# A change to a kernel

A Trainium2 kernel in raw Bass. Each change is traced through the code before it is run; then its result is given, and at the end why.

## The inputs

From the reference program:

~~~python
D_MODEL = 2048
BATCH = 1
SEQ = 512
DEPTH = 1
HEAD_DIM = 64
N_Q_HEADS = 16
N_KV_HEADS = 2
GROUP = N_Q_HEADS // N_KV_HEADS
WINDOW = 128
BLOCK = 128
ROT_DIM = HEAD_DIM // 4
ROPE_THETA = 500000.0
Q_W = N_Q_HEADS * HEAD_DIM
KV_W = N_KV_HEADS * HEAD_DIM
SSM_W = D_MODEL // 2
SSM_GC = 16
SSM_G = SSM_W // SSM_GC
SSM_P = 64
D_FF = 4 * D_MODEL
MIX_W = Q_W + SSM_W
IN_W = Q_W + 2 * KV_W + SSM_W + 2 * D_MODEL
EPS = 1e-6
kernel_name = "hybrid_swa_sink_s5_gated_block"
_drawn_inputs = setup_inputs
def setup_inputs(seed: int = 0) -> dict:
    key = jax.random.key(seed)
    ks = jax.random.split(key, 24)
    f32 = jnp.float32
    nrm = lambda k, shp, s: jax.random.normal(k, shp, f32) * s
    x = jax.random.normal(ks[0], (BATCH, SEQ, D_MODEL), f32)
    gain = lambda k: 1.0 + nrm(k, (DEPTH, D_MODEL), 0.02)
    n_idx = jnp.arange(SSM_P, dtype=f32)
    lam_re = -0.5 + nrm(ks[9], (DEPTH, SSM_G, SSM_P), 0.01)
    lam_im = jnp.pi * n_idx[None, None, :] + nrm(ks[10], (DEPTH, SSM_G, SSM_P), 0.01)
    log_dt = jax.random.uniform(ks[11], (DEPTH, SSM_G), f32, math.log(1e-3), math.log(1e-1))
    return {
        "x": x,
        "norm_mix_pre": gain(ks[1]),
        "norm_mix_post": gain(ks[2]),
        "norm_mlp_pre": gain(ks[3]),
        "norm_mlp_post": gain(ks[4]),
        "w_in": nrm(ks[5], (DEPTH, D_MODEL, IN_W), D_MODEL ** -0.5),
        "sinks": nrm(ks[6], (DEPTH, N_Q_HEADS), 0.5),
        "lam_re": lam_re,
        "lam_im": lam_im,
        "log_dt": log_dt,
        "b_re": nrm(ks[12], (DEPTH, SSM_G, SSM_P, SSM_GC), (2 * SSM_GC) ** -0.5),
        "b_im": nrm(ks[13], (DEPTH, SSM_G, SSM_P, SSM_GC), (2 * SSM_GC) ** -0.5),
        "c_re": nrm(ks[14], (DEPTH, SSM_G, SSM_GC, SSM_P), (2 * SSM_P) ** -0.5),
        "c_im": nrm(ks[15], (DEPTH, SSM_G, SSM_GC, SSM_P), (2 * SSM_P) ** -0.5),
        "d_skip": nrm(ks[16], (DEPTH, SSM_G, SSM_GC), 1.0),
        "w_glu": nrm(ks[17], (DEPTH, SSM_W, 2 * SSM_W), SSM_W ** -0.5),
        "w_branch": nrm(ks[18], (DEPTH, MIX_W, D_MODEL), (MIX_W // 2) ** -0.5),
        "w_out": nrm(ks[19], (DEPTH, D_MODEL, D_MODEL), D_MODEL ** -0.5),
        "w_up": nrm(ks[20], (DEPTH, D_MODEL, D_FF), D_MODEL ** -0.5),
        "w_down": nrm(ks[21], (DEPTH, D_FF, D_MODEL), D_FF ** -0.5),
    }
def setup_inputs(seed=0):
    import zlib
    import numpy as np
    out = dict(_drawn_inputs(seed))
    spreads = {}
    factors = {'norm_mix_pre': 2.876,
     'norm_mix_post': 3.72,
     'norm_mlp_pre': 14.307,
     'norm_mlp_post': 52.522,
     'sinks': 6.081,
     'lam_re': 200.0,
     'lam_im': 38.0,
     'log_dt': 39.944,
     'b_re': 52.896,
     'b_im': 52.96,
     'c_re': 52.76,
     'c_im': 53.168}
    for name, (base, spread) in spreads.items():
        noise = np.random.default_rng([zlib.crc32(name.encode()), seed]).standard_normal(out[name].shape)
        drawn = base * np.exp(spread * noise) if base else spread * noise
        out[name] = __import__('jax').numpy.asarray(drawn.astype(out[name].dtype))
    for name, factor in factors.items():
        out[name] = (out[name] * factor).astype(out[name].dtype)
    return out
~~~

## The kernel

This version passes the check below. Parts that the changes do not touch are left out, as marked.

~~~python
from contextlib import ExitStack
import numpy as np
import concourse.bass as bass
from concourse import mybir
F32 = mybir.dt.float32
F32R = mybir.dt.float32r
I32 = mybir.dt.int32
ALU = mybir.AluOpType
ACT = mybir.ActivationFunctionType
AX = mybir.AxisListType.X
P = 128
T = 512
D = 2048
FF = 4 * D
HEAD = 64
N_Q, N_KV = 16, 2
SSM_W, SSM_G, SSM_C, SSM_S = 1024, 64, 16, 64
ROT, THETA = 16, 500000.0
# ... lines 19 to 29 left out
TT_N = T // P
# ... lines 31 to 40 left out
N_SLOT0 = 24
WIN = 192
# ... lines 43 to 50 left out
        self.sem, self.n, self.turn, self.per = sem, 0, None, 0
# ... lines 52 to 54 left out
        self.turn, self.per, self.at = turn, per, self.n
# ... lines 56 to 60 left out
        self.turn, self.per = None, 0
def build(nc, wstream, wdown, xT, x_rows, gains, gain_rows, params, b_rows, b_state, c_pad, consts, cols, out):
# ... lines 63 to 69 left out
    def at(name, shape, kib, dt=F32):
# ... lines 71 to 83 left out
    Q = at("q", [8, T], 128)
    MH = at("m_hi", [KT, T], 112, F32R)
    NPB = 12
    PB = at("probs", [NPB, 2, 256], 144)
    PTB = at("probs_t", [2, 2, 4, P], 168)
# ... lines 89 to 91 left out
    KTOK = at("k_t", [T], 176)
    VTOK = at("v_tok", [TT_N, P], 178.5)
    MASK = at("mask", [2 * P], 181)
    MASK2 = at("mask_by_half", [WIN], 182)
    VSH = at("v_tok_shifted", [TT_N + 1, P], 124)
# ... lines 97 to 163 left out
    MX = at("softmax_max", [2, 8], 207.375)
# ... lines 165 to 168 left out
    with ExitStack() as ctx:
        main = ctx.enter_context(nc.psum_tensor("main", [P, 4, T], F32))
        side = ctx.enter_context(nc.psum_tensor("side", [P, 4, T], F32))
        def sem(name):
            return ctx.enter_context(nc.semaphore(name))
# ... lines 174 to 189 left out
        scores_done, scores_read, exp_ready, nmax_ready, probs_ready = (
            sem("scores_done"), sem("scores_read"), sem("exp_ready"), sem("nmax_ready"), sem("probs_ready"))
        trans_done, pt_ready, pv_done, o_ready = (
            sem("trans_done"), sem("pt_ready"), sem("pv_done"), sem("o_ready"))
# ... lines 194 to 236 left out
        def out_banks(i):
            return main if i % 2 else side
# ... lines 239 to 265 left out
        def prod_banks(k):
            return (side if k % 4 < 2 else main)[:, 2 * (k % 2):2 * (k % 2) + 2]
# ... lines 268 to 278 left out
            return raw_sets.index(s)
        def used(s, half):
            if s >= N_SET:
                return wd_done, N_DONE + 2 * (s - N_SET) + half + 1
            if closes(s):
                return prod_done, first_product(s) + (2 if half == 0 else len(products_of(s)))
            return wd_done, n_done[s] + half + 1
        def weights_of(s):
            return slice(0, 3) if is_first(s) else slice(1, 4)
        def set_buffer(s):
            return (s % 2, s % 2, s % 2, s % 2, 2, 0)[max(0, s - N_SET + 2)] if s >= N_SET else s % 2
        def pair_sums(s):
            raw = RAWD[raw_of(s) % 3]
            return TS[s % 2], raw, raw[:, slice(1, 3) if is_first(s) else slice(0, 2)]
        def set_part(s, half):
            if s >= N_SET:
                return PLAIN[s - N_SET][:, 2 * half:2 * half + 2]
            if is_early(s) and not is_first(s):
                return RAWD[raw_of(s) % 3][:, 2 * half:2 + half]
            if half == (1 if is_first(s) else 0):
                return TS[s % 2][:]
            return RAWD[raw_of(s) % 3][:, 1:3] if is_first(s) else T3[third_of(s) % 2][:].unsqueeze(1)
        def part_ops(s, half):
            return slice(2 * half, 2 * half + (1 if half and s < N_SET and not is_first(s) else 2))
        def plain_banks(t):
            return prod_banks(N_PROD + t)
        def last_rows(t):
            return ACC[:, 1, 2 * (t // 2):2 * (t // 2) + 2, t % 2]
        def first_rows(t):
            return ACC[:, 0, 2 * (t // 2):2 * (t // 2) + 2, t % 2]
        def scaled_rows(t):
            return ACC[:, 1, 4 + t] if t < TT_N - 1 else ACC[:, 0, 6]
        block = ctx.enter_context(nc.Block())
        def x_pair(r):
            return x_landed[r % 4], 16 if r <= 5 else 32
        def group_of(slot, first):
            return [slot - first] if 0 <= slot - first < 8 else []
        def window(g):
            return slice(P, 2 * P) if g < 2 else slice(0, WIN)
# ... lines 318 to 324 stand in the diff
        def late(n, k, k_last):
            return [c for c in ssm_at(n, k) if c < CT - 1] + [c for c in ssm_at(n, k_last) if c == CT - 1]
        @block.sync
        def _(sp):
            for h, landed in enumerate((first_raw, raw_landed[0])):
                sp.dma_start(RAW[:, 0, 2 * h:2 * h + 2],
                             wstream[0].rearrange("p (k m) -> p k m", k=4)[:, 2 * h:2 * h + 2]).then_inc(landed, 16)
            for k in (2, 3):
                sp.dma_start(XT[:, k], xT[k]).then_inc(x_first[k], 16)
            for n in range(1, RING):
                if n >= 2:
                    sp.wait_ge(*x_pair(n))
                sp.dma_start(RAW[:, n], wstream[n].rearrange("p (k m) -> p k m", k=4)).then_inc(raw_landed[n], 16)
            with sp.Fori(1, N_UNIT // RING) as i:
                for s in range(RING):
                    sp.wait_ge(lo_ready, (i - 1) * RING + s + 1)
                    sp.dma_start(RAW[:, s], wstream[i * RING + s].rearrange("p (k m) -> p k m", k=4)
                                 ).then_inc(raw_landed[s], 16)
            for n, s in enumerate(raw_sets):
                if n == 0:
                    sp.wait_ge(lo_ready, N_UNIT - 4)
                elif n < 3:
                    sp.wait_ge(lo_ready, N_UNIT - 3 + n)
                else:
                    x = raw_sets[n - 3]
                    if not is_early(x):
                        sp.wait_ge(wd_sum, summed.index(x) + 1)
                    if is_first(x):
                        sp.wait_ge(wd_lo, 2 * x + 1)
                    elif is_early(x):
                        sp.wait_ge(wd_lo, 2 * x + 2)
                    else:
                        sp.wait_ge(wd_third, thirds.index(x) + 1)
                if n == PER:
                    sp.wait_ge(a_stored, 16 * N_PAIR)
                    sp.wait_ge(unit_done, N_UNIT)
                    for kk in (4, 5):
                        sp.dma_start(AF[kk][:], a_dram[kk][:, 0:4]).then_inc(ax_landed[kk], 16)
                if n == PER + 3:
                    for kk in (4, 5):
                        sp.dma_start(AS[kk][:], a_dram[kk][:, 4:7]).then_inc(ay_landed[kk], 16)
                r, w = slice(0, 3), weights_of(s)
                x = wdown[column_of(s), pair_of(s)][:, w]
                if is_early(s) and is_first(s):
                    r, x = slice(1, 3), wdown[column_of(s), pair_of(s)][:, 1:3]
# ... lines 370 to 376 left out
            sp.dma_start(G3[:], gain_rows[1:2].to_broadcast([P, D])).then_inc(g3_landed, 16)
# ... lines 378 to 380 left out
            for t, parts in enumerate((1, 1, 1, 2)):
                for cb in range(2):
                    x = (first_rows, scaled_rows)[cb](t)
                    for c in range(parts):
                        n += 1
                        sp.wait_ge(out_ready, n)
                        r = slice(c * (2 // parts), (c + 1) * (2 // parts))
# ... lines 388 to 391 left out
        def _(pool):
# ... lines 393 to 405 left out
            pool.dma_start(MASK[:], consts[:, 1152:1408]).then_inc(consts_landed, 16)
            for h in range(2):
                pool.dma_start(MASK2[64 * h:64 * h + 64], consts[0:64, 1152:1152 + WIN]).then_inc(consts_landed, 16)
# ... lines 409 to 413 left out
            for q in range(4):
                for g in range(2):
                    r = 32 * q + 16 * g
                    pool.dma_start(CW[r:r + 16].rearrange("p k (c s) -> p k c s", c=CT),
                                   coef_dram[:, :, q, g].unsqueeze(0).to_broadcast([16, 4, CT, SSM_S])
# ... lines 419 to 425 left out
            def rotation(c):
                if c >= 2:
                    pool.wait_ge(state_ready, 4 * (c - 1))
                rot, tiles = E[c % 2], slice(4 * c, 4 * c + 4)
                plink(nc.gpsimd.tensor_copy(rot[:, :, :, 0:EJ], E0[:, tiles]))
                n = EJ
                while n < LC:
                    k = n.bit_length()
                    pr, pi = (PW[:, k, x, tiles].unsqueeze(2).unsqueeze(3).to_broadcast([P, 4, 2, n]) for x in range(2))
# ... lines 435 to 454 left out
            def coef(k, c, width):
                x = AST[:, k, 4 * c:4 * c + 4]
                if width == 1:
                    return x.unsqueeze(2).to_broadcast([P, 4, 32])
                return x.unsqueeze(2).unsqueeze(3).to_broadcast([P, 4, 2, 32])
# ... lines 460 to 504 left out
            def load_gain(b):
                pool.dma_start(G1C[:], gain_rows[0:1, b * T:b * T + T].to_broadcast([P, T])).then_inc(g1_landed, 16)
# ... lines 507 to 516 left out
            def block_sums(k):
                pool.wait_ge(a_ready, k + 1)
                ptt(OPS[:, 4:6], OPS[:, 1:3], OPS[:, 0:1].to_broadcast([P, 2, 256]), ALU.subtract)
                ptt(OPS[:, 6], OPS[:, 1], OPS[:, 3], ALU.subtract)
                ptt(OPS[:, 7:9], OPS[:, 0:3:2], OPS[:, 3:4].to_broadcast([P, 2, 256]), ALU.subtract).then_inc(sums_ready, 1)
# ... lines 522 to 539 left out
            def early_sums(n):
# ... lines 541 to 544 left out
                ptt(o[:, 0:2], b12.to_broadcast([P, 2, T]), b11, ALU.add)
                ptt(o[:, 2:4], b21.to_broadcast([P, 2, T]), b11, ALU.add)
# ... lines 547 to 550 left out
            def by_gain(i):
# ... lines 552 to 554 left out
                ptt(x, x, G3[:, i % 2 * T:i % 2 * T + T].unsqueeze(1).to_broadcast([P, 2, T]), ALU.mult).then_inc(scaled, 1)
# ... lines 556 to 577 left out
        def _(act):
# ... lines 579 to 620 left out
            def load_bw(c):
# ... lines 622 to 624 left out
                for q in range(4):
                    for g in range(2):
                        r = slice(32 * q + 16 * g, 32 * q + 16 * g + 16)
# ... lines 628 to 630 left out
            def attention(slot):
                for k in range(4):
                    for g in group_of(slot, N_SLOT0 + 2):
                        a = 4 * g + k
                        act.wait_ge(trans_done, a + 1)
                        if g >= 1:
                            act.wait_ge(pv_done, g)
                        if g < 2:
                            o, bank = PTB[:, :, 1, k], side[:, 2].rearrange("p (h b q) -> p h b q", h=2, b=2)[:, :, 1]
                        else:
                            o = PTB[:].rearrange("p h b k q -> p (h b) k q")[:, 0:3, k]
                            bank = side[:, 2, 0:3 * P].rearrange("p (j q) -> p j q", j=3)
                        nc.scalar.activation(o, bank, ACT.Copy).then_inc(pt_ready, 1)
                    for g in group_of(slot, N_SLOT0 + 1):
                        if k == 0:
                            act.wait_ge(nmax_ready, g + 1)
                        for h in range(4 * k, 4 * k + 4) if k < 2 else ():
                            p = probs((4 * g + h // 2) % NPB, g)[:, h % 2]
# ... lines 649 to 652 left out
                for g in group_of(slot, N_SLOT0 + 3):
                    act.wait_ge(pv_done, g + 1)
                    n, i = g // 2, 4 * (g % 2)
                    nc.scalar.activation(Q[:, i:i + 4, n * P:n * P + P],
                                         side[:, 3].rearrange("p (i t) -> p i t", i=4), ACT.Copy).then_inc(o_ready, 1)
            for n in range(8, U_GATE):
                unit(n, 0)
                if n == 9:
                    act.wait_ge(cols_landed, 16)
                    act.wait_ge(stat_done, 1)
                    nc.scalar.activation(RSTD[:], side[:, 3], ACT.Sqrt, bias=COLS[:, EPS_C:EPS_C + 1],
# ... lines 664 to 677 left out
                if n == 16:
                    act.wait_ge(coef_turned, 1)
                    nc.scalar.activation(CT4[:], side[:, 2, 0:P], ACT.Copy).then_inc(rows_ready, 1)
# ... lines 681 to 684 left out
                if n == 23:
                    act.wait_ge(vt_done, 1)
                    nc.scalar.activation(VTOK[:], side[:, 2].rearrange("p (n d) -> p n d", n=4),
                                         ACT.Copy).then_inc(v_ready, 1)
                    nc.scalar.activation(VSH[:, 1:4], side[:, 3, 0:3 * P].rearrange("p (n d) -> p n d", n=3),
                                         ACT.Copy).then_inc(v_ready, 1)
                    nc.scalar.activation(VSH[0:64, 4], side[0:64, 3, 3 * P:4 * P], ACT.Copy).then_inc(v_ready, 1)
                    nc.scalar.activation(VSH[64:128, 0], side[64:128, 1, 0:P], ACT.Copy).then_inc(v_ready, 1)
                if n >= N_SLOT0 + 2:
# ... lines 694 to 701 left out
            def direct_weights(c):
# ... lines 703 to 705 left out
                for q in range(4):
                    r = slice(32 * q, 32 * q + 32)
                    ins = nc.scalar.activation(CBD[r, c % 2, 32 * q:32 * q + 32], side[r, 1, 0:32], ACT.Copy)
# ... lines 709 to 759 left out
            for j in range(2, 16):
                unit(U_GLU, j)
                if j == 2:
                    act.wait_ge(unit_done, U_GLU)
                    act.wait_ge(gate_stored, 16 * 2 * CT)
                    for k in range(CT):
                        nc.scalar.activation(OAH[:, k], Q[:, k], ACT.Copy).then_inc(oah_ready, 1)
# ... lines 767 to 801 left out
            def h2_hi(p, c):
                act.wait_ge(turned, 8 * p + c + 1)
                for i in range(2):
                    k = 2 * c + i
                    ins = nc.scalar.activation(HH2[:, p, k], side[:, c % 4, 2 * i * P:2 * i * P + 2 * P], ACT.Copy,
# ... lines 807 to 853 left out
            nc.scalar.activation(RSTD2[:], side[:, 3], ACT.Copy).then_inc(rstd2_ready, 1)
# ... lines 855 to 890 left out
            def down_hi(s, half):
                if s < 2:
                    act.wait_ge(unit_done, N_UNIT - 3 + 2 * s + half)
                elif s == N_SET + 2:
                    act.wait_ge(block_ready, 8)
                elif s == N_SET + 3:
                    act.wait_ge(*used(N_SET, half))
                else:
                    act.wait_ge(*used(s - 2, half))
# ... lines 900 to 903 left out
                elif half == 1 and is_early(s):
                    first = [x for x in range(s % 2, s + 1, 2) if is_early(x) and is_first(x)]
                    act.wait_ge(early_landed[s % 2], 16 * len(EARLY) // 2 + 16 * len(first))
                elif half == (1 if is_first(s) else 0):
                    act.wait_ge(wd_sum, summed.index(s) + 1)
                elif half == 0:
# ... lines 910 to 912 left out
                nc.scalar.activation(WHD[set_buffer(s)][:, part_ops(s, half)], set_part(s, half), ACT.Copy).then_inc(wd_hi, 1)
# ... lines 914 to 923 left out
            for s in range(N_SET + 2):
                n = len(products_of(s)) if s < N_SET and closes(s) and is_fresh(s) else 0
                for half, js in enumerate((range(0, min(2, n)), range(2, n))):
                    for j in js:
                        first_copy(s, j)
                    down_hi(s + 2, half)
# ... lines 930 to 962 left out
        def _(v):
            step = Count(dve_step)
            def link(ins):
                ins.then_inc(dve_step, 1)
                step.n += 1
                v.wait_ge(dve_step, step.value())
# ... lines 969 to 971 left out
            tt, stt, ts = nc.vector.tensor_tensor, nc.vector.scalar_tensor_tensor, nc.vector.tensor_scalar
# ... lines 973 to 979 left out
            def both(ap):
                return ap.unsqueeze(1).to_broadcast([P, 2, T])
            def h_lo(ks):
                for k in ks:
                    v.wait_ge(xh_ready, k + 1)
                    stt(out=HL[:, k], in0=XT[:, k], scalar=GAIN[:, 0, k:k + 1],
# ... lines 986 to 989 left out
            def exp(part, out_, x, k, r, q):
# ... lines 991 to 996 left out
                link(stt(out=r, in0=k, scalar=-LN2_HI, in1=x, op0=ALU.mult, op1=ALU.add))
                link(stt(out=r, in0=k, scalar=-LN2_LO, in1=r, op0=ALU.mult, op1=ALU.add))
                link(ts(q, r, EXP_COEF[0], None, ALU.mult))
                for coef in EXP_COEF[1:3]:
                    link(stt(out=q, in0=q, scalar=coef, in1=r, op0=ALU.add, op1=ALU.mult))
            def exp_end(out_, k, r, q):
                for coef in EXP_COEF[3:]:
                    link(stt(out=q, in0=q, scalar=coef, in1=r, op0=ALU.add, op1=ALU.mult))
                link(stt(out=out_, in0=q, scalar=1.0, in1=out_, op0=ALU.add, op1=ALU.mult))
# ... lines 1006 to 1011 left out
            def angles():
# ... lines 1013 to 1016 left out
                for part in TWO_PI:
                    link(stt(out=A[4], in0=A[8], scalar=-part, in1=A[4], op0=ALU.mult, op1=ALU.add))
                link(ts(A[4], A[4], -PI_SAFE, PI_SAFE, ALU.max, ALU.min))
                link(stt(out=A[5], in0=A[4], scalar=-1.0, in1=A[4], op0=ALU.mult, op1=ALU.max))
# ... lines 1021 to 1077 left out
            def powers(part):
                t1, t2 = A[8], A[9]
                for k in range(1, 5) if part == 1 else range(5, NPOW):
# ... lines 1081 to 1084 left out
                    link(stt(out=PW[:, k, 1], in0=c_, scalar=2.0, in1=s_, op0=ALU.mult, op1=ALU.mult))
            def rotation_start(part):
# ... lines 1087 to 1089 left out
                for k in (0, 1) if part == 0 else range(2, EJ.bit_length() - 1):
                    n = 1 << k
                    t1 = tmp[8][:, 0:ST * n].rearrange("p (s j) -> p s j", s=ST)
                    t2 = tmp[9][:, 0:ST * n].rearrange("p (s j) -> p s j", s=ST)
                    er, ei = E0[:, :, 0, 0:n], E0[:, :, 1, 0:n]
                    pr = PW[:, k + 1, 0].unsqueeze(2).to_broadcast([P, ST, n])
                    pi = PW[:, k + 1, 1].unsqueeze(2).to_broadcast([P, ST, n])
                    tt(t1, er, pr, ALU.mult)
                    link(tt(t2, ei, pi, ALU.mult))
                    link(tt(E0[:, :, 0, n:2 * n], t1, t2, ALU.subtract))
                    tt(t1, er, pi, ALU.mult)
                    link(tt(t2, ei, pr, ALU.mult))
                    ins = tt(E0[:, :, 1, n:2 * n], t1, t2, ALU.add)
                    if 2 * n < EJ:
                        link(ins)
                    else:
                        link_to(ins, start_ready, 1)
            def normed(out_, b):
                v.wait_ge(unit_done, UNIT_END[b])
                link_to(tt(out_, pair(b), both(RSTD[:]), ALU.mult), bank_read, b + 1)
            SWAP = [r ^ 8 if r < ROT else r for r in range(32)]
            def rope_q(b):
                x = Q[:, 2 * b:2 * b + 2]
                v.wait_ge(consts_landed, 80)
                link(nc.vector.stream_shuffle(KV[:], x, SWAP))
                tt(x, x, both(ROPE[:, 0]), ALU.mult)
                link(tt(KV[:], KV[:], both(ROPE[:, 1]), ALU.mult))
                link_to(tt(x, x, KV[:], ALU.add), rope_done, b + 1)
            def rope_k():
                v.wait_ge(vt_done, 1)
                link(nc.vector.stream_shuffle(KV[:, 1], KV[:, 0], SWAP))
                tt(KV[:, 0], KV[:, 0], ROPE[:, 0], ALU.mult)
                link(tt(KV[:, 1], KV[:, 1], ROPE[:, 1], ALU.mult))
                link_to(tt(KTOK[:], KV[:, 0], KV[:, 1], ALU.add), rope_done, 5)
            UNIT_END = {b: 4 * b + 4 if b else 7 for b in range(9)}
            def normalise(g):
                v.wait_ge(exp_ready, g + 1)
                link(tt(RS[:, g % 2], RS[:, g % 2], SES[:, g % 2], ALU.add))
                link(nc.vector.reciprocal(RS[:, g % 2], RS[:, g % 2]))
                for k in range(8):
# ... lines 1130 to 1153 stand in the diff
                link(tt(mx, mx, sinks, ALU.max))
# ... lines 1155 to 1170 stand in the diff
                v.wait_ge(bh_ready, k + 1)
                x, e = ((BB, 1), (BE, 0))[k]
                link_to(tt(BC[:, :, 1, e], x[:], BC[:, :, 0, e].bitcast(F32), ALU.subtract), bl_ready, k + 1)
            def clear_bw(k):
                nc.vector.memset(BW[k][:], 0.0).then_inc(bw_zeroed, 1)
                v.wait_ge(bw_zeroed, k + 1)
            v.wait_ge(first_hi, 1)
            tt(WL[:, 0, 0:2], RAW[:, 0, 0:2], WH[:, 0, 0:2].bitcast(F32), ALU.subtract).then_inc(first_lo, 1)
            v.wait_ge(small_landed, 16)
            h_lo(range(0, 1))
            v.wait_ge(hi_ready, 1)
            tt(WL[:, 0, 2:4], RAW[:, 0, 2:4], WH[:, 0, 2:4].bitcast(F32), ALU.subtract).then_inc(lo_ready, 1)
            h_lo(range(1, 4))
            unit(1, 0)
            time_step(0)
            h_lo(range(4, 8))
            unit(2, 0)
            unit(3, 0)
            time_step(1)
            x_sum(1)
            h_lo(range(8, 12))
            unit(4, 0)
            h_lo(range(12, 16))
            unit(5, 0)
            x_sum(2)
            x_sum(3)
            link(tt(SUM0[:, 0:2], SUM0[:, 0:2], SUM0[:, 2:4], ALU.add))
            link_to(tt(SUM0[:, 0], SUM0[:, 0], SUM0[:, 1], ALU.add), xsum_step, 4)
            unit(6, 0)
            unit(7, 0)
            params_at = {8: ((angles,),), 9: ((decay, 0),), 10: ((decay, 1),),
                         11: ((coefficients, 0),), 12: ((coefficients, 1),), 13: ((powers, 1),), 14: ((powers, 2),),
                         16: ((rotation_start, 0),), 17: ((rotation_start, 1),),
                         20: ((b_bar,),), 21: ((b_even,),), 22: ((b_lo, 0), (b_lo, 1)), 24: ((clear_bw, 0),)}
            def low_and_inputs(n):
                unit(n, 0)
                if n in (25, 30, 34):
                    b = (n - 5) // 4
                    normed(U[:, 2 * b - 10:2 * b - 8], b)
            for n in range(8, U_GATE):
                if n < N_SLOT0 + 2:
# ... lines 1212 to 1216 left out
                if n in (9, 10, 13, 17):
                    b = {9: 0, 10: 1, 13: 2, 17: 3}[n]
                    normed(Q[:, 2 * b:2 * b + 2], b)
# ... lines 1220 to 1225 left out
                if n == N_SLOT0 + 2:
                    v.wait_ge(b_stored, 16)
                if n >= N_SLOT0 + 2:
# ... lines 1229 to 1235 left out
            def rotate_in(c, q):
                s = c * 4 + q
                e, x = E[c % 2], V[:, c % 2, q]
                cos_, nsin = (e[:, q, r].unsqueeze(1).to_broadcast([P, 4, LC]) for r in range(2))
                bank = side[:, q].rearrange("p (a j) -> p a j", a=4)
# ... lines 1241 to 1249 left out
                tt(m0, bank, cos_, ALU.mult)
                tt(m1, bank, nsin, ALU.mult).then_inc(bu_read, 1)
# ... lines 1252 to 1254 left out
            def scans(c):
                x = V[:, c % 2]
                def scan(q, r, k, first):
                    a = x[:, q, r, 1 + k * LC:1 + (k + 1) * LC]
                    m = MAG[:, 4 * c + q:4 * c + q + 1].to_broadcast([P, LC])
# ... lines 1260 to 1277 left out
            def rotate_back(c, q):
                s = c * 4 + q
                e, x = E[c % 2], V[:, c % 2, q]
                cos_, nsin = (e[:, q, r].unsqueeze(1).unsqueeze(1).to_broadcast([P, 2, 2, LC]) for r in range(2))
# ... lines 1282 to 1298 left out
            def y_out(c):
                v.wait_ge(c_done, c + 1)
                y = U[:, c].rearrange("p (j two) -> p j two", two=2)
                link_to(stt(out=y, in0=y, scalar=COLS[:, D_SKIP + c:D_SKIP + c + 1], in1=by_time(side[:, 0]),
# ... lines 1303 to 1352 left out
            for j in range(2, 16):
# ... lines 1354 to 1360 left out
                if j in (4, 6):
                    for k in range(2 * j - 8, 2 * j - 4):
                        v.wait_ge(oah_ready, k + 1)
                        tt(OAL[:, k], Q[:, k], OAH[:, k].bitcast(F32), ALU.subtract).then_inc(oal_ready, 1)
# ... lines 1365 to 1410 left out
            link(nc.vector.reduce_sum(ROW[:, 0], SSQ[:, :, 0:3], AX))
# ... lines 1412 to 1426 left out
            def residual(t, r):
                stt(out=XR[t][:, r], in0=Z[:, t, r], scalar=ROW[:, 1, t:t + 1], in1=XR[t][:, r],
                    op0=ALU.mult, op1=ALU.add).then_inc(x1_ready, 1)
            def h2_lo(p, c):
# ... lines 1431 to 1433 left out
                for i in range(2):
                    k = 2 * c + i
                    ins = stt(out=HL2[:, p, k], in0=side[:, c % 4, 2 * i * P:2 * i * P + 2 * P],
# ... lines 1437 to 1439 left out
            every, quarters = slice(0, D), [slice(c * T, c * T + T) for c in range(4)]
# ... lines 1441 to 1468 left out
            def up(k):
# ... lines 1470 to 1472 left out
                link_to(stt(out=x, in0=x, scalar=0.0, in1=x, op0=ALU.max, op1=ALU.mult), a_ready, k + 1)
# ... lines 1474 to 1508 left out
            def two_sums(s):
# ... lines 1510 to 1516 left out
                tt(o[:], one.to_broadcast([P, 2, T]), pair_, ALU.add).then_inc(wd_sum, 1)
            def down_lo(s, half):
                v.wait_ge(wd_hi, 2 * s + half + 1)
                r, b = part_ops(s, half), set_buffer(s)
                tt(WLD[b][:, r], set_part(s, half), WHD[b][:, r].bitcast(F32), ALU.subtract).then_inc(wd_lo, 1)
            def gather(s, j):
                k, slot = first_product(s) + j, products_of(s)[j][2]
                o = ACC[:, column_of(s), slot]
# ... lines 1525 to 1548 left out
            for s in range(N_SET):
# ... lines 1550 to 1554 left out
                for half in range(2):
                    down_lo(s + 2, half)
# ... lines 1557 to 1563 left out
            for half in range(2):
                down_lo(N_SET + 2, half)
            for i in range(3, 8):
                combine(1, i)
            for half in range(2):
                down_lo(N_SET + 3, half)
# ... lines 1570 to 1581 left out
            def rows_out(t, cb, r=slice(0, 2)):
                x = (first_rows, scaled_rows)[cb](t)[:, r]
                y = X1F[t][:, cb * 1024 + r.start * T:cb * 1024 + r.stop * T].rearrange("p (n c) -> p n c", c=T)
                stt(out=x, in0=x, scalar=ROW[:, 7, t:t + 1], in1=y, op0=ALU.mult, op1=ALU.add).then_inc(out_ready, 1)
# ... lines 1586 to 1608 left out
            stt(out=ROW[:, 4, t:t + 1], in0=ROW[:, 5, t:t + 1], scalar=1.0 / D, in1=ROW[:, 4, t:t + 1],
# ... lines 1610 to 1613 left out
            for cb in range(2):
                for c in range(2):
                    rows_out(t, cb, slice(c, c + 1))
        @block.tensor
        def _(pe):
            mm = nc.tensor.matmul
            def product(n, s, banks, m0, xh, xl, k0, first, last, between=None, ready=None, halves=False):
# ... lines 1621 to 1624 left out
                for k in range(4):
# ... lines 1626 to 1629 left out
                    for m in range(2):
                        wh, wl = WH[:, s, k, m * P:m * P + P], WL[:, s, k, m * P:m * P + P]
                        o = banks[:, m0 + m]
                        mm(o, wh, xh[:, k0 + k], start=first and k == 0, stop=False)
                        mm(o, wh, xl[:, k0 + k], start=False, stop=False)
                        ins = mm(o, wl, xh[:, k0 + k], start=False, stop=last and k == 3)
                    if k == 3:
                        ins.then_inc(unit_done, 1)
                    if between is not None:
                        between(k)
            def take_bank(b):
                if not isinstance(b, int) or b >= 2:
                    pe.wait_ge(bank_read, b - 1)
            pe.wait_ge(ones_set, 1)
            for _ in range(11):
                mm(side[:, 0, 0:P], ONES[:], ONES[:], start=True, stop=True)
            for n in range(8):
                b, j = n % 2, n // 2
                product(n, n % 4, main, 2 * b, HH, HL, 4 * j, j == 0, j == 3,
                        ready=(lambda k: pe.wait_ge(xl_ready, 4 * j + k + 1)) if b == 0 else None, halves=n == 0)
                if n == 5:
                    pe.wait_ge(ones_set, 1)
                    pe.wait_ge(xsum_step, 4)
                    mm(side[:, 3], ONES[:], SUM0[:, 0], start=True, stop=True).then_inc(stat_done, 1)
            for n in range(8, U_U):
                b, j = n // 4, n % 4
                if j == 0:
                    take_bank(b)
                product(n, j, main, 2 * (b % 2), HH, HL, 4 * j, j == 0, j == 3)
                if n == 13:
                    pe.wait_ge(consts_landed, 80)
                    pe.wait_ge(coef_ready, 1)
                    nc.tensor.transpose(side[:, 2, 0:P], AST[:, 0:4].rearrange("p k s -> p (k s)"), IDENT[:]
                                        ).then_inc(coef_turned, 1)
            def attention(slot, k):
                for g in group_of(slot, N_SLOT0 + 3) if k == 0 else ():
                    n = g // 2
                    pe.wait_ge(pt_ready, 4 * g + 4)
                    if g >= 1:
                        pe.wait_ge(o_ready, g)
                    if g < 2:
                        for b in range(2):
# ... lines 1672 to 1703 stand in the diff
                    pe.wait_ge(probs_ready, g + 1)
                    if a >= 1:
                        pe.wait_ge(pt_ready, a)
                    p = PB[:, a % NPB]
                    if g < 2:
                        for b in range(2):
# ... lines 1710 to 1716 stand in the diff
                b, j = 5 + (n - U_U) // 4, (n - U_U) % 4
                if j == 0:
                    take_bank(b)
                if n == N_SLOT0:
                    pe.wait_ge(rope_done, 5)
                    pe.wait_ge(v_ready, 4)
                product(n, n % 4, main, 2 * (b % 2), HH, HL, 4 * j, j == 0, j == 3,
                        (lambda k: attention(n, k)) if n >= N_SLOT0 else None)
                if n == 21:
                    pe.wait_ge(bank_read, 5)
                    for t in range(4):
                        ins = nc.tensor.transpose(side[:, 2, t * P:t * P + P], KV[:, 1, t * P:t * P + P], IDENT[:])
                    for t in range(4):
                        w = min(P, T - 64 - t * P)
                        ins = nc.tensor.transpose(side[0:w, 3, t * P:t * P + P], KV[:, 1, 64 + t * P:64 + t * P + w], IDENT[:])
                    nc.tensor.transpose(side[:, 1, 0:P], KV[:].rearrange("p a t -> p (a t)")[:, T - 64:T + 64], IDENT[:]
                                        ).then_inc(vt_done, 1)
            def bu(c):
# ... lines 1735 to 1741 stand in the diff
                    pe.wait_ge(bu_read, 4 * c)
                    pe.wait_ge(cbt_ready, c)
                if c >= 2:
                    pe.wait_ge(y_read, c - 1)
                bw = BW[c % 2][:].bitcast(F32R)
                for r in range(2):
                    for e in range(2):
                        for k, (wp, up_) in enumerate(((0, 0), (1, 0), (0, 1))):
                            for q in range(4):
                                g = slice(32 * q, 32 * q + 32)
                                ins = mm(side[:, q, r * QC:r * QC + QC], bw[g, wp, e, r], UHL[g, up_, e * QC:e * QC + QC],
                                         start=e == 0 and k == 0, stop=e == 1 and k == 2)
                ins.then_inc(bu_done, 1)
            def cb(c):
                pe.wait_ge(bu_read, 4 * c + 2)
                pe.wait_ge(c_landed[c % 2], 16 * (c // 2 + 1))
                pe.wait_ge(bst_ready, c + 1)
                for q in range(4):
                    for r in range(2):
                        ins = mm(side[32 * q:32 * q + 32, 1, 0:32], BS[:, q, r], CST[c % 2][:, 0, q, r],
                                 start=r == 0, stop=r == 1)
                ins.then_inc(cb_done, 1)
            def cs(c):
                pe.wait_ge(cbt_ready, c + 1)
                pe.wait_ge(ca_ready, c + 1)
                if c >= 1:
                    pe.wait_ge(y_read, c)
                if c + 1 < CT:
                    pe.wait_ge(bu_read, 4 * c + 5)
                x = V[:, c % 2]
                u = U[:, c].rearrange("p (j two) -> p two j", two=2)
                mm(side[:, 0, 0:QC], CBD[:, c % 2], u[:, 0], start=True, stop=False)
                pe.wait_ge(state_ready, 4 * c + 4)
                for odd in range(2):
                    for r in range(2):
                        for q in range(4):
                            ins = mm(side[32 * q:32 * q + 32, 0, odd * QC:odd * QC + QC],
                                     CST[c % 2][:, 1 - odd, q, r], x[:, q, r, odd:odd + QC],
# ... lines 1780 to 1814 left out
            def product_rows(n, s, banks, xh, xl, k0, first, last):
                pe.wait_ge(lo_ready, n + 1)
                wh, wl = (w[:, s].rearrange("p a m -> p (a m)") for w in (WH, WL))
                for k in range(2):
                    c = slice(k * T, k * T + T)
                    for t in range(TT_N):
                        r = slice(t * P, t * P + P)
                        mm(banks[:, t], xh[:, k0 + k, r], wh[:, c], start=first and k == 0, stop=False)
                        mm(banks[:, t], xl[:, k0 + k, r], wh[:, c], start=False, stop=False)
                        ins = mm(banks[:, t], xh[:, k0 + k, r], wl[:, c], start=False, stop=last and k == 1)
                ins.then_inc(unit_done, 1)
            def row_products(t, s, bank, xh, xl, k0, first, last):
                wh, wl = (w[:, s].rearrange("p a m -> p (a m)") for w in (WH, WL))
                r = slice(t * P, t * P + P)
                for k in range(2):
                    c = slice(k * T, k * T + T)
                    mm(bank, xh[:, k0 + k, r], wh[:, c], start=first and k == 0, stop=False)
                    mm(bank, xl[:, k0 + k, r], wh[:, c], start=False, stop=False)
                    ins = mm(bank, xh[:, k0 + k, r], wl[:, c], start=False, stop=last and k == 1)
# ... lines 1834 to 1840 left out
            def turn(p, chunks):
                for c in chunks:
# ... lines 1843 to 1848 left out
                    for i in range(2):
                        k = 2 * c + i
                        for h in range(2):
                            ins = nc.tensor.transpose(side[:, c % 4, (2 * i + h) * P:(2 * i + h) * P + P],
# ... lines 1853 to 1869 left out
            def half_product(p, j):
                pe.wait_ge(lo_ready, U_UP + j + 1)
                for k in range(4):
                    if k % 2 == 0:
                        pe.wait_ge(h2l_ready, 8 * p + 2 * j + k // 2 + 1)
                    for m in range(2):
# ... lines 1876 to 1878 left out
                        mm(o, wh, xh, start=j == 0 and k == 0, stop=False)
                        mm(o, wh, xl, start=False, stop=False)
                        ins = mm(o, wl, xh, start=False, stop=j == 3 and k == 3)
# ... lines 1882 to 1892 left out
            for h in range(N_GROUP):
                for j in range(4 if h == 0 else 0, 8):
# ... lines 1895 to 1899 left out
                    if h == 0 and j == 5:
                        pe.wait_ge(diag_ready, 1)
                        for t in range(TT_N):
                            ins = mm(side[:, 3, t * P:t * P + P], ONES[:], DG[:, t], start=True, stop=True)
                        ins.then_inc(spread_done, 1)
            def down_mm(o, x, a, r, wh, wl, first, last):
                mm(o, x[:, a, 0, r], wh, start=first, stop=False)
                mm(o, x[:, a, 1, r], wh, start=False, stop=False)
                return mm(o, x[:, a, 0, r], wl, start=False, stop=last)
            def down_product(s, j, o):
# ... lines 1910 to 1912 left out
                for q in range(2):
                    ins = down_mm(o[:, q], x, a, slice(q * P, q * P + P), WHD[s % 2][:, op], WLD[s % 2][:, op],
# ... lines 1915 to 1934 left out
            def plain(s, kh, i, q, o, first, last):
                w, b = WHOLE[kh][i % 2], set_buffer(s)
                return down_mm(o, AF[s % 2].bitcast(F32R), 2 * kh + i // 2, slice(q * P, q * P + P),
# ... lines 1938 to 1976 left out
def head_order():
    return np.concatenate([np.arange(h * HEAD, h * HEAD + HEAD) for i in range(8) for h in (i, 8 + i)])
def stream(w_in, w_glu, w_branch, w_out, w_up):
    q = N_Q * HEAD
    kv = 2 * N_KV * HEAD
# ... lines 1982 to 2003 left out
def shape_constants():
    half = ROT // 2
    inv = np.float32(THETA) ** (-np.arange(half, dtype=np.float32) * np.float32(2.0) / np.float32(ROT))
    ang = np.arange(T, dtype=np.float32)[None, :] * inv[:, None].astype(np.float32)
    cos, sin = np.ones((P, T), np.float32), np.zeros((P, T), np.float32)
    for h in (0, HEAD):
        for d in range(half):
            for e in (d, d + half):
# ... lines 2012 to 2017 left out
    rest = np.where(inside, far, -far).astype(np.float32)
    return np.concatenate([cos, sin, np.eye(P, dtype=np.float32), rest], axis=1)
# ... lines 2020 to 2037 left out
def kernel(**inputs):
# ... lines 2039 to 2041 left out
    one = {k: v[0] for k, v in a.items() if k != "x"}
    heads = [h for i in range(8) for h in (i, 8 + i)]
    cols = np.zeros((P, 32), np.float32)
    cols[:, 0:8] = by_partition(one["d_skip"].reshape(-1))
    cols[:, 8:24] = one["sinks"][heads][None, :]
# ... lines 2047 to 2071 left out
~~~

## The check

Each version is built for the chip and then run in the instruction-level simulator with its race detector on. The run must end, and the outputs must be finite and agree with the reference within bounds. A version can fail by a data race, a semaphore race, a deadlock, NaN or inf, wrong values, a read of memory that it has not written, or a refusal by the build. The simulator fills memory that was never written with NaN and refuses most reads of bytes that still belong to an earlier tile.

## Change 1, to the kernel above

~~~diff
--- before.py
+++ after.py
@@ -318,7 +318,10 @@
         def probs(i, g):
             if g < 2:
                 return PB[:, i, :, P:2 * P]
-            return PB[:, i].rearrange("p h c -> p (h c)")[:, 0:2 * WIN].rearrange("p (h c) -> p h c", h=2)
+            return flat_probs(i).rearrange("p (h c) -> p h c", h=2)
+        def flat_probs(i):
+            x = PB[:, i - i % 2:i - i % 2 + 2].rearrange("p a h c -> p (a h c)")
+            return x[:, 2 * WIN * (i % 2):2 * WIN * (i % 2) + 2 * WIN]
         def ssm_at(n, k):
             c, r = divmod(n - N_SSM0 - k, SSM_PER)
             return [c] if r == 0 and 0 <= c < CT else []
@@ -1130,24 +1133,26 @@
                     p = probs((4 * g + k // 2) % NPB, g)[:, k % 2]
                     ins = ts(p, p, RS[:, g % 2, k:k + 1], None, ALU.mult)
                 link_to(ins, probs_ready, g + 1)
-            def mask_scores(a):
-                v.wait_ge(scores_done, a + 1)
+            def mask_scores(n):
+                a, g = 2 * n, n // 2
+                v.wait_ge(scores_done, n + 1)
                 if a >= NPB:
-                    v.wait_ge(trans_done, a - NPB + 1)
-                r = window(a // 4)
-                mask = MASK[:, r] if a < 8 else MASK2[:]
-                mask = mask.unsqueeze(1).to_broadcast([P, 2, r.stop - r.start])
-                return stt(out=probs(a % NPB, a // 4), in0=side[:, 0:2, r],
+                    v.wait_ge(trans_done, a - NPB + 2)
+                r = window(g)
+                w = r.stop - r.start
+                mask = (MASK[:, r] if g < 2 else MASK2[:]).unsqueeze(1).to_broadcast([P, 4, w])
+                bank = side[:, 0:2].rearrange("p a (h c) -> p (a h) c", h=2)[:, :, 0:w]
+                return stt(out=pair_probs(a % NPB, g), in0=bank,
                            scalar=HEAD ** -0.5, in1=mask, op0=ALU.mult, op1=ALU.min).then_inc(scores_read, 1)
+            def pair_probs(a, g):
+                if g < 2:
+                    return PB[:, a:a + 2, :, P:2 * P].rearrange("p a h c -> p (a h) c")
+                return PB[:, a:a + 2].rearrange("p a h c -> p (a h c)")[:, 0:4 * WIN].rearrange("p (m c) -> p m c", m=4)
             def maxima(g, half):
-                v.wait_ge(scores_read, 4 * g + 2 * half + 2)
+                v.wait_ge(scores_read, 2 * g + half + 1)
                 a = (4 * g + 2 * half) % NPB
-                mx = MX[:, g % 2, 4 * half:4 * half + 4].rearrange("p (a h) -> p a h", a=2)
-                if g < 2:
-                    x = PB[:, a:a + 2, :, P:2 * P]
-                else:
-                    x = PB[:, a:a + 2].rearrange("p a h c -> p a (h c)")[:, :, 0:2 * WIN].rearrange("p a (h c) -> p a h c", h=2)
-                link(nc.vector.reduce_max(mx, x, AX))
+                mx = MX[:, g % 2, 4 * half:4 * half + 4]
+                link(nc.vector.reduce_max(mx, pair_probs(a, g), AX))
             def maxima_done(g):
                 mx = MX[:, g % 2]
                 sinks = COLS[:, SINK + 8 * (g % 2):SINK + 8 * (g % 2) + 8]
@@ -1155,16 +1160,16 @@
                 tt(SMK[:, g % 2], sinks, mx, ALU.subtract)
                 link_to(ts(NMX[:, g % 2], mx, -1.0, None, ALU.mult), nmax_ready, g + 1)
             def attention(slot, between):
-                for k in range(4):
+                for half in range(2):
                     for g in group_of(slot, N_SLOT0):
-                        mask_scores(4 * g + k)
-                        if k % 2:
-                            maxima(g, k // 2)
-                    if k == 0:
+                        mask_scores(2 * g + half)
+                    if half == 0:
                         between()
-                    if k == 2:
+                    else:
                         for g in group_of(slot, N_SLOT0 + 1):
                             normalise(g)
+                    for g in group_of(slot, N_SLOT0):
+                        maxima(g, half)
                 for g in group_of(slot, N_SLOT0):
                     maxima_done(g)
             def b_lo(k):
@@ -1672,32 +1677,34 @@
                             ins = mm(side[HEAD * b:HEAD * b + HEAD, 3], VTOK[:, n, HEAD * b:HEAD * b + HEAD],
                                      PTB[:, b, 1].rearrange("p a q -> p (a q)"), start=True, stop=True)
                     else:
+                        q = [slice(64 * h, 64 * h + 64) for h in range(2)]
+                        heads = [slice(HEAD * b, HEAD * b + HEAD) for b in range(2)]
+                        outs = [side[d, 3].rearrange("p (i t) -> p i t", i=4) for d in heads]
+                        wide = ((VTOK[:, n - 1], VSH[:, n]), (VSH[:, n], VTOK[:, n]))
+                        rest = ((VTOK[:, n], VSH[:, n - 1]), (VSH[:, n + 1], VTOK[:, n - 1]))
                         for h in range(2):
-                            q = slice(64 * h, 64 * h + 64)
-                            heads = [slice(HEAD * b, HEAD * b + HEAD) for b in range(2)]
-                            outs = [side[d, 3].rearrange("p (i t) -> p i t", i=4)[:, :, q] for d in heads]
-                            wide = ((VTOK[:, n - 1], VSH[:, n]), (VSH[:, n], VTOK[:, n]))[h]
-                            rest = ((VTOK[:, n], VSH[:, n - 1]), (VSH[:, n + 1], VTOK[:, n - 1]))[h]
                             for b, d in enumerate(heads):
-                                mm(outs[b], wide[b][:, d], PTB[:, b, 0, :, q], start=True, stop=False)
+                                mm(outs[b][:, :, q[h]], wide[h][b][:, d], PTB[:, b, 0, :, q[h]], start=True, stop=False)
+                        for h in range(2):
                             for b, d in enumerate(heads):
-                                values = rest[b][d, d]
-                                ins = mm(outs[b], values, PTB[d, 0, 1, :, q], start=False, stop=True)
+                                ins = mm(outs[b][:, :, q[h]], rest[h][b][d, d], PTB[d, 0, 1, :, q[h]], start=False, stop=True)
                     ins.then_inc(pv_done, 1)
-                for g in group_of(slot, N_SLOT0):
-                    a, n = 4 * g + k, g // 2
-                    if a >= 1:
-                        pe.wait_ge(scores_read, a)
-                    for b in range(2):
-                        r = slice(HEAD * b, HEAD * b + HEAD)
-                        if g < 2:
-                            ins = mm(side[:, b, P:2 * P], Q[r, a % 8, n * P:n * P + P],
-                                     KTOK[r, n * P:n * P + P], start=True, stop=True)
-                        else:
-                            for h in range(2):
-                                q0 = n * P + 64 * h
-                                ins = mm(side[64 * h:64 * h + 64, b, 0:WIN], Q[r, a % 8, q0:q0 + 64],
-                                         KTOK[r, q0 - P:q0 - P + WIN], start=True, stop=True)
+                for g in group_of(slot, N_SLOT0) if k % 2 == 0 else ():
+                    n = g // 2
+                    if 2 * g + k // 2 >= 1:
+                        pe.wait_ge(scores_read, 2 * g + k // 2)
+                    for x in range(2):
+                        for h in range(1 if g < 2 else 2):
+                            for b in range(2):
+                                i = (x + b) % 2
+                                r, c0 = slice(HEAD * b, HEAD * b + HEAD), 256 * b
+                                if g < 2:
+                                    ins = mm(side[:, i, c0:c0 + P], Q[r, (4 * g + k + i) % 8, n * P:n * P + P],
+                                             KTOK[r, n * P:n * P + P], start=True, stop=True)
+                                else:
+                                    q0 = n * P + 64 * h
+                                    ins = mm(side[64 * h:64 * h + 64, i, c0:c0 + WIN], Q[r, (4 * g + k + i) % 8, q0:q0 + 64],
+                                             KTOK[r, q0 - P:q0 - P + WIN], start=True, stop=True)
                     ins.then_inc(scores_done, 1)
                 for g in group_of(slot, N_SLOT0 + 2):
                     a = 4 * g + k
@@ -1710,7 +1717,7 @@
                             ins = nc.tensor.transpose(side[:, 2, (2 * b + 1) * P:(2 * b + 2) * P], p[:, b, P:2 * P], IDENT[:])
                     else:
                         for j in range(3):
-                            x = p.rearrange("p h c -> p (h c)")[:, j * P:j * P + P]
+                            x = flat_probs(a % NPB)[:, j * P:j * P + P]
                             ins = nc.tensor.transpose(side[:, 2, j * P:j * P + P], x, IDENT[:])
                     ins.then_inc(trans_done, 1)
             for n in range(U_U, U_GATE):
@@ -1735,7 +1742,7 @@
                 pe.wait_ge(bw_landed[c % 2], 16 * 8 * (c // 2 + 1))
                 pe.wait_ge(ul_ready, c + 1)
                 if c == 0:
-                    pe.wait_ge(scores_read, 32)
+                    pe.wait_ge(scores_read, 16)
                     pe.wait_ge(pt_ready, 32)
                     pe.wait_ge(o_ready, 8)
                 else:
~~~

### Trace

1. Hunks in order:
   - `probs` / new `flat_probs`: for g ≥ 2, slots of `PB` are repacked in pairs, 768 of 1024 words.
   - `mask_scores`: one call per pair, index n = 0..15, reading `side` banks 0 and 1 as four 256-column halves. `pair_probs` is new, and `scores_done`/`scores_read` now count pairs.
   - `maxima`: waits `2 * g + half + 1` and reduces `pair_probs`.
   - VectorE `attention`: two halves; `maxima` comes after `between()` or `normalise`.
   - PE probability-times-values: for g ≥ 2, the four `wide` matmuls come first, then the four `rest` matmuls, all into `side` bank 3.
   - PE scores: four heads per step, at k = 0 and 2, columns `256 * b`.
   - PE transposes read `flat_probs`; `bu` waits `scores_read` 16.

2. Is the repacking consistent? `PB` is [12, 2, 256], so a pair holds 1024 words.
   - For g ≥ 2, `flat_probs(8)` is words 0:384 of pair 8–9 and `flat_probs(9)` is words 384:768.
   - `pair_probs(8, 2)` views 0:768 as 4 × 192, so rows 0,1 are slot 8 and rows 2,3 are slot 9. These are the same bytes.
   - The transposes take three 128-word pieces of 384. Every one of those words is written by the mask instruction.
   - For g < 2 all views use words 128:256 of each half.

3. Does slot reuse still wait long enough, now that slot 1 shares bytes with slot 0's region? Group 3 has n = 6, a = 12, slots 0 and 1.
   - The wait is `trans_done` ≥ 12 − 12 + 2 = 2, so both old tenants have been transposed.
   - n = 7 waits for 4. The last, n = 15, a = 30, waits for 20, which covers tenants 18 and 19.
   - All reuse stays inside a pair, so `a - NPB + 2` closes it.

4. Score columns: for g < 2, `side[:, i, c0:c0 + P]` with c0 = 0 or 256. The reader's halves begin at 0 and 256 with w = 128. For g ≥ 2, partitions 0–63 and 64–127 are both written over 192 columns, and w = 192.
   - Bank i, half b holds head `(4 * g + k + i) % 8` of KV head b. The reader's `(a h)` order puts that in slot a + i, row b.
   - Each score matmul is a complete group with `start=True, stop=True`. A later start in the same bank clears bits and leaves data, so nothing is lost here.

5. Semaphore totals: 8 groups × 2 steps = 16 increments of `scores_done` and of `scores_read`.
   - PE at g = 0, k = 0 does not wait; at k = 2 it waits for 1; at g = 1, k = 0 for 2; at g = 7, k = 2 for 15.
   - `bu` waits for 16, the full count. `maxima(7, 1)` waits for 16.
   - VectorE waits `scores_done` n + 1 from 1 to 16. The counts match.

6. Does the new order deadlock? In slot 24 + g, PE issues scores at k = 0; VectorE masks n = 2g, runs `between()`, and PE at k = 2 needs that mask.
   - The mask at half 1 needs the k = 2 scores. `normalise(g − 1)` then needs `exp_ready`, fed from `nmax_ready` for g − 1, which the preceding slot set.
   - For g = 3 the mask needs `trans_done` 2, from group 0's transposes in slot 26, one slot earlier. No cycle shows.

7. Row tiles: for g < 2 the order is KV 0 → bank 0, KV 1 → bank 1, KV 0 → bank 1, KV 1 → bank 0. The second and third matmuls use operand rows 64–127 and 0–63 and write one bank and the same quadrants.
   - The Trainium skill's PSUM page says software must keep different row tiles off one bank at the same time, and that matmuls complete in issue order. Near-simultaneous writes at the handover are therefore a hazard on silicon.
   - Both are on one engine queue. Whether the race detector sees it cannot be settled from the printed lines, so it stays a possible fault.

8. Next, the values matmul for g ≥ 2. Does spreading the starts disturb the sums? `outs[b]` is `side[d, 3]`: 512 fp32, exactly one 2 KiB bank, on partitions 0–63 (b = 0) or 64–127 (b = 1). The columns for h are i·128 + 64h .. +64, so h = 0 and h = 1 share both bank and quadrants.
   - Previously, h = 0 ran wide (start) and rest (no start), finishing before h = 1's start.
   - Now the sequence for b = 0 is:
     - wide h = 0, `start=True`: bits cleared over the bank on quadrants 0,1, then set on h = 0's columns.
     - wide h = 1, `start=True`: bits cleared over the same bank and quadrants, then set on h = 1's columns only.
     - rest h = 0, `start=False`: bits on h = 0's columns are clear, so it overwrites.
     - rest h = 1, `start=False`: bits set, so it adds.

9. Could anything set the h = 0 bits again between those instructions? The b = 1 matmuls write partitions 64–127, other quadrants. ScalarE reads bank 3 only after `pv_done`, and `pv_done` is incremented after the final rest. The PE queue completes matmuls in order, so the sequence of step 8 holds on every schedule. The PSUM page says that where one group's start clears another's bits, the next unflagged matmul overwrites the partial sum and no error is raised.

10. Size: for h = 0 the `wide` product covers 128 of the 192 keys, and all of that is replaced by the `rest` product over 64 keys. This hits the first 64 queries of each 128-token block for n = 1, 2, 3, in all 16 heads, six groups. All data is finite. `act` copies it into `Q` as the attention output, which feeds the branch product.

11. Remaining places: `reduce_max` from [P, 4, w] into MX[:, g % 2, 4 values] has matching shapes. The `stt` has one PSUM tensor, one SBUF mask and an fp32 SBUF output, which is legal on VectorE. The later `maxima` still follow the `scores_read` wait that orders them behind the mask writes.

12. Weighing: the row-tile handover in step 7 comes earlier in time but is only possible. The lost wide partial sums in steps 8–10 are certain on every schedule. Forecast: the run should end with finite outputs that miss the reference, because attention for half the queries of blocks 1–3 drops two thirds of its keys.

Verdict before the run: it gives wrong values (chance of passing: 4 in 100).

### Result

The version failed with a data race.

~~~text
PsumBankConflict: PSUM bank conflict (core 0): PE WRITE(side) and the earlier PE WRITE(side) both use PSUM bank 5, partitions 0-31, and nothing orders them: the earlier instruction is PE instruction #606 and engine PE is only synchronized with PE instructions through #550. PSUM collision: two Tensor Engine matmuls from different row tiles (stationary operands at SBUF partitions 64 and 0, tiling mode 64x128) write the same PSUM bank quadrant (partitions 0-127 and 0-127) without ordering. The PE array runs different row tiles of one tiling mode concurrently; on trn2 this is NRT error 1004 (PSUM_COLLISION) at 4 or more fp32 columns per matmul and silently wrong sums at 1-2 columns.
Prior Instruction I-8450 :  PE Matmult out=[dt.float32@side_set+768:[[2048, 128], [1, 128]]] in=[dt.float32@k_t_68_set+32768:[[512, 64], [1, 128]], dt.float32@q_61_set+262656:[[4096, 64], [1, 128]]] start_tensor_calc=True stop_tensor_calc=True tile_size=(64, 128) tile_position=(64, 0) 
Current Instruction I-8451 :  PE Matmult out=[dt.float32@side_set+512:[[2048, 128], [1, 128]]] in=[dt.float32@k_t_68_set:[[512, 64], [1, 128]], dt.float32@q_61_set+512:[[4096, 64], [1, 128]]] start_tensor_calc=True stop_tensor_calc=True tile_size=(64, 128) tile_position=(0, 0) 
~~~

## Trying a fix

Step 7 found this: operand partitions 64 then 0 (#606, then the current matmul), both into bank 5, which is `side` bank 1, at g < 2. The same swap occurs for g ≥ 2. Steps 8 to 10 name a second fault, mended too: the second `wide` start.

~~~diff
--- before.py
+++ after.py
@@ -190,4 +190,5 @@
         scores_done, scores_read, exp_ready, nmax_ready, probs_ready = (
             sem("scores_done"), sem("scores_read"), sem("exp_ready"), sem("nmax_ready"), sem("probs_ready"))
+        scores_turn = sem("scores_turn")
         trans_done, pt_ready, pv_done, o_ready = (
             sem("trans_done"), sem("pt_ready"), sem("pv_done"), sem("o_ready"))
@@ -1685,5 +1686,5 @@
                         for h in range(2):
                             for b, d in enumerate(heads):
-                                mm(outs[b][:, :, q[h]], wide[h][b][:, d], PTB[:, b, 0, :, q[h]], start=True, stop=False)
+                                mm(outs[b][:, :, q[h]], wide[h][b][:, d], PTB[:, b, 0, :, q[h]], start=h == 0, stop=False)
                         for h in range(2):
                             for b, d in enumerate(heads):
@@ -1695,4 +1696,7 @@
                         pe.wait_ge(scores_read, 2 * g + k // 2)
                     for x in range(2):
+                        if x == 1:
+                            ins.then_inc(scores_turn, 1)
+                            pe.wait_ge(scores_turn, 2 * g + k // 2 + 1)
                         for h in range(1 if g < 2 else 2):
                             for b in range(2):
~~~

The wait puts completion of every x = 0 matmul before the banks swap row tiles; `scores_read` orders the next step. Its counts run 1 to 16, each increment issued before its wait, so no deadlock follows. With `start=h == 0` both column sets begin clear and both sums survive. Risks are the extra semaphore, a checker that wants a start per column range, and faults in left-out lines; these look modest. Chance of passing: 84 in 100.

The patched version stopped with an error in the simulator.

~~~text
RuntimeError: I-8724: start=False matmul into side outside an open accumulation group in that PSUM bank (none started, already stopped, or the data belongs to another group): missing start=True?
~~~

### A second try, on top of the first

The first try's repair of the row-tile handover is not what this message complains of: no bank conflict is reported. Its patch of the second fault fell short. The message names a `start=False` matmul into `side` outside an open group, and `wide` at h = 1 is the line newly given that flag. After `rest` at h = 0 carries `stop=True`, `rest` at h = 1 also arrives in a bank whose group may already be stopped. The message does not say which of the two I-8724 is. One opening shared by two column sets is what the simulator refuses, although the written-bits alone would allow it. The repair must give each h its own start and finish it before the next start clears the bank's bits. So `wide` gets `start=True` back, and `rest` runs inside the same h, as in the passing version. The scores keep `scores_turn`.

~~~diff
--- before.py
+++ after.py
@@ -1686,6 +1686,5 @@
                         for h in range(2):
                             for b, d in enumerate(heads):
-                                mm(outs[b][:, :, q[h]], wide[h][b][:, d], PTB[:, b, 0, :, q[h]], start=h == 0, stop=False)
-                        for h in range(2):
+                                mm(outs[b][:, :, q[h]], wide[h][b][:, d], PTB[:, b, 0, :, q[h]], start=True, stop=False)
                             for b, d in enumerate(heads):
                                 ins = mm(outs[b][:, :, q[h]], rest[h][b][d, d], PTB[d, 0, 1, :, q[h]], start=False, stop=True)
~~~

Each h now opens its columns with `wide` and closes them with `rest` before the next start, in the order that passed before the change. The b groups stay on separate quadrants. `pv_done` still rides on the last `rest`, so no count moves. The remaining risk is a fault later in the run or one in left-out lines, such as a stale `scores_read` count. The printed counts agree, so a pass is likely. Chance of passing: 90 in 100.

The patched version passed the check.

The run confirms that the patched version passes; it was not run on a chip. The patch cures both faults: it adds a wait at the score handover and takes back the order with all `wide` matmuls first. No run tested either hunk alone. "One opening shared by two column sets is what the simulator refuses" is not shown: the early `stop=True` fits too. So "must give each h its own start" is unproven.

## Why change 1 failed

The deciding rule is in the message and in the Trainium skill's PSUM page: two row tiles of one tiling mode may not write one bank quadrant at once, and software must order them. Issue order and disjoint columns are not enough. Before the change, `side[:, b, P:2 * P]` kept each row tile in its own bank. A chip is harmed: 128 columns are above the 4 at which error 1004 comes.

The trace in hindsight. Step 7 picked the right pair, then set "Both are on one engine queue" against it and left it as "a possible fault"; step 12 made that "only possible". In-order completion does not keep two row tiles from running together: the Trainium skill's TensorE page gives starts about 4 ns apart for matmuls in different row groups. With no `wait_ge` between the two, the printed code leaves the pair unordered on every schedule. Step 12 was therefore wrong to rank the handover below the lost sums, and its forecast that the run should end with finite outputs failed.

Steps 8 to 10 hold by the PSUM page's bit rule. No run showed the lost sum itself, because the race in group 0 stops the check before g ≥ 2. The patched version does not have it: for each h, `rest` now follows `wide` before the next start clears the bits.

To carry over. When a change alters which PSUM bank a matmul writes or at which partitions its operands start, list for each bank quadrant which row tile writes it; writes from two different row tiles of one tiling mode with nothing but queue order between them are a race, even in disjoint columns.
